# A change to a kernel

A Trainium2 kernel in raw Bass. Each change is traced through the code before it is run; then its result is given, and at the end why.

## The inputs

From the reference program:

~~~python
D_MODEL = 1024
BATCH = 1
SEQ = 1024
DEPTH = 1
GRID_W = 64
CTX_LEN = 256
D_MIX = D_MODEL
HG_WIDTH = D_MIX // 2
HG_HEAD_DIM = 128
HG_HEADS = HG_WIDTH // HG_HEAD_DIM
HG_EXPAND = 128
HG_KDIM = HG_HEADS * HG_EXPAND
POOL_WIDTH = D_MIX - HG_WIDTH
POOL_WINDOWS = (2, 4, 8, 16)
POOL_GROUP = POOL_WIDTH // len(POOL_WINDOWS)
IN_COLS = 2 * HG_KDIM + HG_KDIM + 2 * HG_WIDTH + POOL_WIDTH
CHUNK = 64
N_EXPERTS = 32
TOP_K = 4
D_FF = D_MODEL
SWIGLU_LIMIT = 7.0
SWIGLU_ALPHA = 1.702
MOE_BLOCK = 128
EPS = 1e-6
kernel_name = "hybrid_hgrn2_pool_moe_dit_block"
_drawn_inputs = setup_inputs
def setup_inputs(seed: int = 0) -> dict:
    key = jax.random.key(seed)
    ks = jax.random.split(key, 26)
    L, D, E, F = DEPTH, D_MODEL, N_EXPERTS, D_FF
    nrm = lambda k, s, sc: jax.random.normal(k, s, jnp.float32) * sc
    return {
        "x": nrm(ks[0], (BATCH, SEQ, D), 1.0),
        "c": nrm(ks[1], (BATCH, D), 1.0),
        "ctx": nrm(ks[2], (BATCH, CTX_LEN, D), 1.0),
        "c_ctx": nrm(ks[3], (D,), 1.0),
        "w_ada": nrm(ks[4], (L, D, 6 * D), 0.5 / math.sqrt(D)),
        "b_ada": nrm(ks[5], (L, 6 * D), 0.02),
        "g_pre_mix": 1.0 + nrm(ks[6], (L, D), 0.02),
        "g_post_mix": 1.0 + nrm(ks[7], (L, D), 0.02),
        "g_pre_ffn": 1.0 + nrm(ks[8], (L, D), 0.02),
        "g_post_ffn": 1.0 + nrm(ks[9], (L, D), 0.02),
        "w_in": nrm(ks[10], (L, D, IN_COLS), 1.0 / math.sqrt(D)),
        "w_out": nrm(ks[11], (L, D_MIX, D), 1.0 / math.sqrt(D_MIX)),
        "hgrn_lb_logits": nrm(ks[12], (L + 1, 2, HG_KDIM), 0.1),
        "hgrn_norm": 1.0 + nrm(ks[13], (L, HG_WIDTH), 0.02),
        "pool_w": nrm(ks[14], (L, len(POOL_WINDOWS), POOL_GROUP, POOL_GROUP), 1.0 / math.sqrt(POOL_GROUP)),
        "pool_scale": 1.0 + nrm(ks[15], (L, POOL_WIDTH), 0.1),
        "w_router": nrm(ks[16], (L, D, E), 1.0 / math.sqrt(D)),
        "b_router": nrm(ks[17], (L, E), 0.01),
        "w_gate": nrm(ks[18], (L, E, D, F), 1.0 / math.sqrt(D)),
        "b_gate": nrm(ks[19], (L, E, F), 0.01),
        "w_up": nrm(ks[20], (L, E, D, F), 1.0 / math.sqrt(D)),
        "b_up": nrm(ks[21], (L, E, F), 0.01),
        "w_down": nrm(ks[22], (L, E, F, D), 1.0 / math.sqrt(F)),
        "b_down": nrm(ks[23], (L, E, D), 0.01),
    }
def setup_inputs(seed=0):
    import zlib
    import numpy as np
    out = dict(_drawn_inputs(seed))
    spreads = {}
    factors = {'ctx': 6.955,
     'c_ctx': 8.0,
     'g_pre_mix': 3.838,
     'g_post_mix': 3.349,
     'g_post_ffn': 8.0,
     'hgrn_lb_logits': 8.0,
     'hgrn_norm': 5.713,
     'b_router': 3.001,
     'b_gate': 8.0,
     'b_up': 8.0,
     'b_down': 8.0}
    for name, (base, spread) in spreads.items():
        noise = np.random.default_rng([zlib.crc32(name.encode()), seed]).standard_normal(out[name].shape)
        drawn = base * np.exp(spread * noise) if base else spread * noise
        out[name] = __import__('jax').numpy.asarray(drawn.astype(out[name].dtype))
    for name, factor in factors.items():
        out[name] = (out[name] * factor).astype(out[name].dtype)
    return out
~~~

## The kernel

This version passes the check below. Parts that the changes do not touch are left out, as marked.

~~~python
import itertools
from contextlib import ExitStack
import concourse.bass as bass
from concourse import mybir
ALU = mybir.AluOpType
ACT = mybir.ActivationFunctionType
AX_X = mybir.AxisListType.X
F32 = mybir.dt.float32
BF16 = mybir.dt.bfloat16
U32 = mybir.dt.uint32
I32 = mybir.dt.int32
P = 128
KIB = 1024
EPS = 1e-6
SWIGLU_LIMIT = 7.0
SWIGLU_ALPHA = 1.702
TOP_K = 4
GRID_W = 64
WINDOWS = (2, 4, 8, 16)
PAD = max(WINDOWS) // 2
LEVELS = 7
BLOCK = 128
GROUP = 32
GROUPS = BLOCK // GROUP
def hybrid_block_kernel(nc, x, c, ctx_tok, c_ctx, w_ada, b_ada, g_pre_mix, g_post_mix, g_pre_ffn,
                        g_post_ffn, w_in, w_out, lb_logits, hgrn_norm, pool_w, pool_scale, w_router,
                        b_router, w_gate, b_gate, w_up, b_up, w_down, b_down, out):
    SEQ, D = x.shape[1], x.shape[2]
    CTX = ctx_tok.shape[1]
    KT = D // P
    TL, TC = SEQ // P, CTX // P
    NT, TOK = TL + TC, SEQ + CTX
    HG = hgrn_norm.shape[1]
    HEADS = HG // P
    NE = w_router.shape[2]
    GRID_H = SEQ // GRID_W
    NG = len(WINDOWS)
    HALF, QUARTER = D // 2, D // 4
    ITEMS = NE + TOP_K * SEQ // BLOCK - 1
    NTAB = ITEMS + 5
    NCOL = NE * SEQ // GROUP
    QW = 256
    NQ = D // QW
    with ExitStack() as st:
        def sem(name):
            return st.enter_context(nc.semaphore(name))
        def region(lo, hi):
            at = [16512 + int(lo * KIB)]
            def take(name, *shape, dt=F32, parts=P):
                n = 2 if dt == BF16 else 4
                for s in shape:
                    n *= s
                t = nc.alloc_sbuf_tensor_at(name, [parts, *shape], dt, offset=at[0])
                at[0] += (n + 31) // 32 * 32
                assert at[0] <= 16512 + hi * KIB, name
                return t
            return take
        ps = st.enter_context(nc.psum_tensor("ps", [P, 8, 512], F32))
        xn_dram = nc.dram_tensor("xn_rows", [SEQ + BLOCK, D], F32).ap()
        y_dram = nc.dram_tensor("y_rows", [SEQ + BLOCK, D], F32).ap()
        slot_dram = nc.dram_tensor("slot_rows", [GROUP * NCOL, 2], I32).ap()
# ... lines 62 to 93 left out
        wo_sb = region(0, 32)("w_out", KT, D)
        x1 = region(108, 140)("x1", TL, D)
        r = region(141, 165)
        hx2T = [r("hx2T0", KT, P), r("hx2T1", KT, P)]
        xn_t = [r("xn0", D), r("xn1", D)]
        gain = [None, r("gain_ffn", D)]
        gain[0] = r("gain_mix", D)
        bias_rows = region(185, 187)("bias_rows", 2, QUARTER)
        biasT = region(191, 193)("bias_t", 2 * KT, NE)
        wide_t = region(177, 181)("wide_t", D)
        b_dn = region(173, 177)("b_dn", D)
        wT = region(161, 162)("wT", TL // 4, P)
        r = region(149, 157)
        y0_sb = [r(f"y0_{b}", HALF) for b in range(4)]
        r = region(181, 185)
        y0_sb += [r(f"y0_{b}", HALF) for b in range(4, 6)]
        slot_tab = region(64, 72)("slot_tab", NCOL, 2, dt=I32)
        row_tab = region(169.5, 170.5)("row_tab", NCOL // GROUPS, dt=I32)
        r = region(104, 108)
        int_e, int_first = r("int_e", NTAB, dt=I32), r("int_first", NE, dt=I32)
        int_c, int_q = r("int_c", NTAB + 1, dt=I32), r("int_q", NTAB, dt=I32)
        int_last, int_n = r("int_last", NE, dt=I32), r("int_n", 8, dt=I32)
        tab_v, tab_c, tab_q = r("tab_v", NTAB), r("tab_c", NTAB), r("tab_q", NTAB)
        tab_w = r("tab_w", NTAB)
        cnt, end_e, is_it = r("cnt", NE), r("end_e", NE), r("is_it", NE)
        by_e = r("by_e", 3, NE)
        of_it, tab_it, first_it = r("of_it", 3), r("tab_it", 3), r("first_it", 2)
        tab_diag = r("tab_diag", 3, NTAB)
        r = region(165, 173)
        of_j = r("of_j", TOP_K, NE)
        oh_j = r("oh_j", TL, TOP_K, NE)
        logit, w_full = r("logit", TL, NE), r("w_full", TL, NE)
        mask_bf, cum_bf = r("mask_bf", TL, NE, dt=BF16), r("cum_bf", TL, NE, dt=BF16)
        r = region(187, 189)
        top_v, top_f = r("top_v", TL, 8), r("top_f", TL, TOP_K)
        top_i, w_sum = r("top_i", TL, 8, dt=U32), r("w_sum", TL)
        w_route = r("w_route", TL, TOP_K)
        w_j = r("w_j", TOP_K, NE)
        r = region(189, 191)
        many, of_e = r("many", NE, TL), r("of_e", 3, NE)
        slot_at, slot_row = r("slot_at", TL, TOP_K, dt=U32), r("slot_row", TL, TOP_K, 2, dt=I32)
        mask_f, pos_f = r("mask_f", NE), r("pos_f", TOP_K)
        r = region(0, 64)
        w_gu = r("w_gu_e", 2, KT, D)
        w_dn = region(72, 104)("w_down_e", KT, D)
        y_all = region(0, 32)("y_all", TL, D)
        r = region(141, 149)
        xg, xr = r("xg", GROUPS, QUARTER), r("xr", GROUPS, KT, GROUP)
        r = region(149, 157)
        hT, yrow = r("hT", GROUPS, KT, GROUP), r("yrow", D)
        sig_t = region(161, 165)("sig_t", GROUPS, KT, GROUP)
        xT = region(177, 181)("xT", KT, BLOCK)
        guT = region(181, 189)("gu_t", GROUPS, 2, KT, GROUP)
# ... lines 147 to 169 left out
        V_BADA, V_GPM, V_GQM, V_GPF, V_GQF, V_C, V_CC = 0, 48, 56, 64, 72, 80, 88
        V_NORM, V_SCALE, V_LB = 96, 100, 104
        chunks, units, homes = [], [], []
        def chunk(parts, new_units, home):
            for u in new_units:
                units.append((*u, len(chunks)))
            chunks.append((parts, len(units)))
            homes.append(home)
        def ring_home():
            return (len(chunks) - KT + 1) % 3
        def chunk_before(n):
            return max(m for m in range(n) if homes[m] == homes[n])
        def free_units(new_units):
            for u in new_units:
                units.append((*u, None))
# ... lines 185 to 188 left out
        def more_ada(count):
            for _ in range(count):
                n = rest_ada.pop(0)
                chunk([(w_ada, n * QW, QW)], [("a", n)], ring_home())
        def forgets(h):
            chunk([(w_in, HG + h * P, P), (w_in, 2 * HG + h * P, P)],
                  [("f", h, d, part) for d in range(2) for part in range(3)], ring_home())
        def queries(h):
            chunk([(w_in, h * P, P)], [("q", h, 0, part) for part in range(2)], ring_home())
        def values_and_ada(h, count):
            vals, home = len(chunks), ring_home()
            chunk([(w_in, 3 * HG + h * P, P), (w_in, 4 * HG + h * P, P)], [], home)
            for t in range(NT):
                units.append(("v", h, t, vals))
                if t >= NT - count:
                    n = rest_ada.pop(0)
                    chunk([(w_ada, n * QW, QW)], [("a", n)], (home + 1 + len(chunks) % 2) % 3)
            chunks[vals] = (chunks[vals][0], len(units))
            return home
        def last_ada(home):
            while rest_ada:
                n = rest_ada.pop(0)
                chunk([(w_ada, n * QW, QW)], [("a", n)], (home + 1 + len(chunks) % 2) % 3)
        def values(h):
            chunk([(w_in, 3 * HG + h * P, P), (w_in, 4 * HG + h * P, P)], [("v", h, t) for t in range(NT)],
                  ring_home())
        def pools_in(g2):
            chunk([(w_in, 5 * HG + g2 * QW, QW)], [("u", 2 * g2 + k, part) for k in range(2) for part in range(2)],
                  ring_home())
        def mixed(h):
            free_units([("t", h, half) for half in range(2)])
        def pooled(g2):
            free_units([("p", g, half) for g in (2 * g2, 2 * g2 + 1) for half in range(2)])
# ... lines 222 to 255 left out
        def after_unit(*u):
            return [w[:len(u)] for w in units].index(u) + 1
        SLOTS = LEVELS + 6
        COST = {"f": 7.0, "q": 7.0, "u": 7.0, "v": 3.5, "a": 1.5, "p": 1.8, "t": 1.2}
        def shared(lo, hi, n):
            total = sum(COST[units[u][0]] for u in range(lo, hi))
            out, at, done = [], lo, 0.0
            for s in range(n):
                start = at
                while at < hi and (s == n - 1 or done < total * (s + 1) / n - 0.5):
                    done += COST[units[at][0]]
                    at += 1
                out.append(range(start, at))
            return out
# ... lines 270 to 278 left out
        SCAN = [[TL, TL + 1, *range(TL - 1)], [TL + 1, TL, *range(TL - 1, 0, -1)]]
        BATCHES = [(d, lo, min(lo + 4, TL + 1)) for d in range(2) for lo in range(0, TL + 1, 4)]
        BOXES = ((0, 1), (2, 3), (), ())
        def state_slot(n):
            return TL if n == 0 else n - 1
        XPARTS = ((0, 4, 0), (4, 4, 0), (TL, TC, 1))
        XGROUPS = [(k, t0, nt, s) for t0, nt, s in XPARTS for k in range(KT)]
        X_ACT = [*range(KT), *range(2 * KT, 3 * KT, 2)]
        X_DVE = [*range(KT, 2 * KT), *range(2 * KT + 1, 3 * KT, 2)]
        X_UNITS = (range(0, 2), range(2, 5), range(5, n_ada_first))
        ROOT_YX = len(XPARTS) + HEADS
        YX_BANK = (3, 1)
        Y0_BANK = (4, 5, 2, 3)
        TAB_AT = (TL + 1) * NE
        FIN = ((0, 1), (1, 3), (3, 5), (5, 8))
        FIN_POOL = (2, 4, 6)
# ... lines 295 to 332 left out
        y_added = sem("y_added")
        fin_sq, fin_scaled, fin_dve, fin_pool, out_done = (
            sem(n) for n in ("fin_sq", "fin_scaled", "fin_dve", "fin_pool", "out_done"))
        Y_ZERO = 1
        W_GATE, W_UP, W_DOWN = (w[0].rearrange("e (k p) n -> e p k n", p=P) for w in (w_gate, w_up, w_down))
        def y0_buffer(n):
            return n % len(y0_sb), n // len(y0_sb)
        def rows_begun(eng, bs):
            for b in bs:
                eng.wait_ge(y0_out[b], 16 * sum(y0_buffer(n)[0] == b for n in range(2 * TL)))
        def last_item(eng):
            return eng.value_load(int_n[0:1, 0:1], min_val=NE - 1, max_val=ITEMS - 1)
        def item_before_last(eng):
            return eng.value_load(int_n[0:1, 1:2], min_val=NE - 2, max_val=ITEMS - 2)
        def item_expert(eng, m):
            if isinstance(m, int) and m == 0:
                return 0
            return eng.value_load(int_e[0:1, bass.ds(m, 1)], min_val=0, max_val=NE - 1)
        def rounds(eng):
            return eng.value_load(int_n[0:1, 2:3], min_val=NE + 2, max_val=ITEMS + 2)
        def item_column(eng, m):
            return eng.value_load(int_c[0:1, bass.ds(m + 1, 1)], min_val=0, max_val=NCOL - GROUPS)
        def item_pair(eng, m):
            return eng.value_load(int_q[0:1, bass.ds(m, 1)], min_val=0, max_val=4096 * NE + 8191)
        def last_item_of(eng, e):
            return eng.value_load(int_last[0:1, bass.ds(e, 1)], min_val=0, max_val=ITEMS - 1)
        def first_item_of(eng, e):
            return eng.value_load(int_first[0:1, bass.ds(e, 1)], min_val=0, max_val=ITEMS - 1)
        def rows_of(w, e, k):
            return w[bass.ds(e, 1), :, k, :].rearrange("o p n -> p (o n)")
        def apart(eng):
            eng.sem_inc(passed, 1)
        def cols(w):
            return w[0].rearrange("(k p) n -> p k n", p=P)
        def chunk_is_used(eng, n):
            eng.wait_ge(proj_psum, chunks[n][1])
        block = st.enter_context(nc.Block())
        @block.sync
        def _(sp):
            def ring_load(n):
                at = 0
                for w, col, width in chunks[n][0]:
                    sp.dma_start(ring[homes[n]][:, :, at:at + width],
                                 cols(w)[:, :, col:col + width]).then_inc(ring_in[homes[n]], 16)
                    at += width
            for k, (t0, nt, _) in enumerate(XPARTS):
                src = x[0] if t0 < TL else ctx_tok[0]
                lo = t0 % TL * P
                sp.dma_start(x_all[:, t0:t0 + nt, :], src[lo:lo + nt * P, :].rearrange("(t p) d -> p t d", p=P)
                             ).then_inc(x_in[k], 16)
            for n in range(KT):
                ring_load(n)
            for n in range(KT, KT + 2):
# ... lines 386 to 426 left out
            sp.wait_ge(tables, 1)
            n_last = last_item(sp)
            with sp.Fori(0, NE - 1) as e:
                last = last_item_of(sp, e)
                for k in range(KT):
                    sp.wait_ge(gu_used, last * KT + (k + 1))
                    sp.dma_start(w_gu[:, 0, k, :], rows_of(W_GATE, e + 1, k)).then_inc(gu_in[k], 16)
                    sp.dma_start(w_gu[:, 1, k, :], rows_of(W_UP, e + 1, k)).then_inc(gu_in[k], 16)
            sp.wait_ge(y_added, n_last * 16 + 16 * (Y_ZERO + 1))
            for t in range(TL):
                sp.dma_start(y_all[:, t, :], y_dram[t * P:(t + 1) * P, :]).then_inc(y_in[t], 16)
# ... lines 438 to 445 left out
        def _(pool):
            count = [0]
            def link(ins):
                count[0] += 1
                ins.then_inc(pool_chain, 1)
                pool.wait_ge(pool_chain, count[0])
            G = nc.gpsimd
# ... lines 453 to 479 left out
            for n, tabl in ((GRID_W, cnt_c), (GRID_H, cnt_r)):
                link(G.iota(cnt_t[:, 0:n], pattern=[[1, n]], base=0, channel_multiplier=0,
                            allow_small_or_imprecise_dtypes=True))
                for g, w in enumerate(WINDOWS):
                    link(G.tensor_scalar(tabl[:, g, :], cnt_t[:, 0:n], float(w // 2), float(n), ALU.add, ALU.min))
                    link(G.tensor_scalar(cnt_l[:, 0:n], cnt_t[:, 0:n], float(-(w // 2)), 0.0, ALU.add, ALU.max))
                    link(G.tensor_tensor(tabl[:, g, :], tabl[:, g, :], cnt_l[:, 0:n], ALU.subtract))
            G.iota(iota_e[:], pattern=[[1, NE]], base=0, channel_multiplier=0, allow_small_or_imprecise_dtypes=True)
# ... lines 488 to 494 left out
            for q in (3, 2, 1):
                link(G.affine_select(out=row_q[:], in_=row_q[:], compare_op=ALU.is_ge, fill=float(q - 1),
                                     base=-GROUP * q, pattern=[[0, GROUPS]], channel_multiplier=1))
            link(G.iota(spare[:], pattern=[[0, 1]], base=SEQ, channel_multiplier=1,
                        allow_small_or_imprecise_dtypes=True))
            link(G.iota(base_f[:], pattern=[[4 * GROUP, GROUPS]], base=4 * SEQ, channel_multiplier=4,
                        allow_small_or_imprecise_dtypes=True))
            link(G.tensor_scalar(row_q[:], row_q[:], float(1 - 4 * GROUP), None, ALU.mult))
            link(G.tensor_tensor(base_f[:], base_f[:], row_q[:], ALU.add))
            link(G.tensor_copy(base_row[:], base_f[:]))
# ... lines 505 to 511 left out
            def put_slots(t):
                pool.wait_ge(slots_found, t + 1)
                for j in range(TOP_K):
                    G.indirect_dma_start(slot_dram, bass.IndirectOffsetOnAxis(ap=slot_at[:, t, j:j + 1], axis=0),
                                         slot_row[:, t, j, :], None).then_inc(slots_put, 16)
            def spread_weights(t):
                link(G.tensor_tensor(w_j[:], oh_j[:, t], slot_row[:, t, :, 1:2].bitcast(F32).to_broadcast([P, TOP_K, NE]),
                                     ALU.mult))
                link(G.tensor_tensor(w_j[:, 0:2, :], w_j[:, 0:2, :], w_j[:, 2:4, :], ALU.add))
                G.tensor_tensor(w_full[:, t, :], w_j[:, 0, :], w_j[:, 1, :], ALU.add).then_inc(w_full_ready, 1)
                pool.wait_ge(w_full_ready, t + 1)
# ... lines 523 to 528 left out
            pool.wait_ge(tables, 1)
            n_last = last_item(pool)
            def gather_begun(m):
                if not (isinstance(m, int) and m < 1):
                    pool.wait_ge(xr_ready, m)
                    apart(pool)
                col = item_column(pool, m)
                G.tensor_tensor(idx_g[:], slot_tab[:, bass.ds(col, GROUPS), 0:1].rearrange("p s o -> p (s o)"),
                                base_row[:], ALU.add).then_inc(gidx_made, 1)
                pool.wait_ge(gidx_made, m + 1)
                apart(pool)
            def gather(g):
                G.indirect_dma_start(xg[:, g, :], None, xn_quarters,
                                     bass.IndirectOffsetOnAxis(ap=idx_g[:, g:g + 1].bitcast(U32), axis=0)
                                     ).then_inc(xg_in, 16)
            def scatter(m):
                col = item_column(pool, m)
                pool.wait_ge(y_added, m * 16 + 16 * Y_ZERO)
                apart(pool)
                G.tensor_copy(idx_s[:], row_tab[:, bass.ds(col >> 2, 1)]).then_inc(sidx_made, 1)
                pool.wait_ge(sidx_made, m + 1)
                pool.wait_ge(yr_ready, m + 3)
                pool.wait_ge(yv_ready, m + 3)
                apart(pool)
                G.indirect_dma_start(y_dram, bass.IndirectOffsetOnAxis(ap=idx_s[:].bitcast(U32), axis=0), yrow[:],
                                     None, compute_op=ALU.add).then_inc(y_added, 16)
# ... lines 555 to 560 left out
            n_before = item_before_last(pool)
            with pool.Fori(0, n_before) as i:
                gather_begun(i + 4)
                for g in range(GROUPS):
                    gather(g)
                scatter(i)
            scatter(n_before)
            scatter(n_last)
            pool.wait_ge(xg_in, n_last * (16 * GROUPS) + 3 * 16 * GROUPS)
            for t in FIN_POOL:
                pool.wait_ge(fin_scaled, t + 1)
                G.tensor_tensor(x1[:, t, :], x1[:, t, :], y_all[:, t, :], ALU.add).then_inc(fin_pool, 1)
        @block.scalar
        def _(act):
            A = nc.scalar
            count = [0]
            def link(ins):
                count[0] += 1
                ins.then_inc(act_chain, 1)
                act.wait_ge(act_chain, count[0])
            def root(n, lo, hi):
                act.wait_ge(var_ready, n + 1)
                A.activation(rs_s[:, lo:hi], rs_v[:, lo:hi], ACT.Sqrt).then_inc(root_ready, 1)
# ... lines 584 to 644 left out
            def squares(k):
                t0, nt, _ = XPARTS[k]
                act.wait_ge(x_in[k], 16)
                for t in range(t0, t0 + nt):
                    ins = A.activation(junk[:], x_all[:, t, :], ACT.Square, accum_out=ssq[:, t:t + 1])
                    if t < t0 + nt - 1:
                        link(ins)
                ins.then_inc(sq_done, 1)
                root(k, t0, t0 + nt)
            def turned(part):
                for g in X_ACT:
                    if g // KT != part:
                        continue
                    k, t0, nt, _ = XGROUPS[g]
                    act.wait_ge(xt0_psum, g + 1)
                    A.copy(hxT[:, k, t0 * P:(t0 + nt) * P], ps[:, 3 + g % 4, 0:nt * P]).then_inc(xt0_act, 1)
# ... lines 661 to 678 left out
            def mix_of_keys(h, lv):
                act.wait_ge(qk_ready, 16 * h + 2 * lv + 2)
                if h and lv == 0:
                    act.wait_ge(u_psum, 6 * h)
                w = 1 << lv
                for d in range(2):
                    last = A.copy(k_mix[:].rearrange("p (b two j) -> p b two j", two=2, j=w)[:, :, d, :],
                                  Kd[d][:, 0:SEQ].rearrange("p (b two j) -> p b two j", two=2, j=w)[:, :, d, :])
                last.then_inc(mix_keys, 1)
# ... lines 688 to 712 left out
            def transposed_tile(t):
                act.wait_ge(xt2_psum, t + 1)
                if t == 0:
                    act.wait_ge(fm_ready, 1)
                if t >= 2:
                    act.wait_ge(logit_psum, t - 1)
                for k in range(KT):
                    last = A.activation(hx2T[t % 2][:, k, :], ps[:, 5 + k // 4, (k % 4) * P:(k % 4 + 1) * P],
                                        ACT.Identity, bias=fm_q[:, 1, k:k + 1], scale=fm_q[:, 0, k:k + 1])
                last.then_inc(xt2_ready, 1)
            def exponents(t):
                act.wait_ge(top_diff, t + 1)
                A.activation(w_route[:, t, :], w_route[:, t, :], ACT.Exp, accum_out=w_sum[:, t:t + 1]
                             ).then_inc(top_exp, 1)
# ... lines 727 to 746 left out
            def weights_turned(t0, nt):
                act.wait_ge(wT_psum, t0 + nt)
                A.copy(wT[:, t0 // 4, :], ps[:, 6 + t0 // 4, 0:P]).then_inc(wT_ready, nt)
# ... lines 750 to 768 left out
            def rows_scaled(m):
                act.wait_ge(xr_ready, m + 1)
                for k in range(KT):
                    if not (isinstance(m, int) and m < 1):
                        act.wait_ge(gu_used, m * KT - (KT - 1 - k))
                        apart(act)
                    A.activation(xT[:, k, :].rearrange("p (g i) -> p g i", i=GROUP), xr[:, :, k, :], ACT.Identity,
                                 bias=fm[:, 1, k:k + 1], scale=fm[:, 0, k:k + 1]).then_inc(xT_ready, 1)
            def sigmoid(m):
                act.wait_ge(gate_ready, m + 1)
                A.activation(sig_t[:].rearrange("p g b i -> p g (b i)"),
                             guT[:, :, 0].rearrange("p g b i -> p g (b i)"), ACT.Sigmoid, scale=SWIGLU_ALPHA
                             ).then_inc(sig_ready, 1)
            def weighted_rows(n):
                col = item_column(act, n - 1)
                act.wait_ge(d_used, n * KT)
                act.wait_ge(y_added, n * 16)
                apart(act)
                for g in range(2):
                    for j in range(4):
                        js = slice(j * GROUP, (j + 1) * GROUP)
                        last = A.activation(yrow[g * GROUP:(g + 1) * GROUP, j * QUARTER:(j + 1) * QUARTER],
                                            ps[js, 4, g * QUARTER:(g + 1) * QUARTER], ACT.Copy,
                                            scale=slot_tab[js, bass.ds(col + g, 1), 1:2].bitcast(F32).rearrange(
                                                "p o s -> p (o s)"))
                last.then_inc(yr_ready, 1)
            act.wait_ge(tables, 1)
            act.wait_ge(slots_in, 16 * 4)
            n_last = last_item(act)
            act.sem_inc(yr_ready, 1)
            rows_scaled(0)
            rows_scaled(1)
            sigmoid(0)
            rows_begun(act, range(2, 4))
            with act.Fori(0, NE - 1) as e:
                first, last = first_item_of(act, e), last_item_of(act, e)
                with act.Fori(first, last + 1) as i:
                    weighted_rows(i)
                    rows_scaled(i + 2)
                    sigmoid(i + 1)
                for k in range(KT):
                    act.wait_ge(d_used, last * KT + (k + 1))
                    act.dma_start(w_dn[:, k, :], rows_of(W_DOWN, e + 1, k)).then_inc(dn_in[k], 16)
            with act.Fori(first_item_of(act, NE - 1), n_last + 1) as i:
                weighted_rows(i)
                rows_scaled(i + 2)
                sigmoid(i + 1)
            weighted_rows(n_last + 1)
            A.activation(rs_s[:, 0:1], rs_v[:, 0:1], ACT.Sqrt)
            for g, (lo, hi) in enumerate(FIN):
                for t in range(lo, hi):
                    act.wait_ge(y_in[t], 16)
                    A.activation(wide_t[:], y_all[:, t, :], ACT.Square, accum_out=ssq[:, t:t + 1]).then_inc(fin_sq, 1)
                    act.wait_ge(fin_sq, t + 1)
                root(ROOT_YX + 2 * TL + g, lo, hi)
        @block.vector
        def _(dve):
            V = nc.vector
            count = [0]
            def link(ins):
                count[0] += 1
                ins.then_inc(dve_chain, 1)
                dve.wait_ge(dve_chain, count[0])
            n_root = [0]
            def rsqrt(n, lo, hi, width):
                n = n_root[0]
                n_root[0] += 1
                c_ = slice(lo, hi)
                V.tensor_scalar(rs_v[:, c_], ssq[:, c_], 1.0 / width, EPS, ALU.mult, ALU.add).then_inc(var_ready, 1)
                dve.wait_ge(root_ready, n + 1)
                link(V.reciprocal(rs_s[:, c_], rs_s[:, c_]))
                link(V.tensor_tensor(rs_t[:, c_], rs_s[:, c_], rs_s[:, c_], ALU.mult))
                link(V.tensor_tensor(rs_t[:, c_], rs_t[:, c_], rs_v[:, c_], ALU.mult))
                link(V.tensor_scalar(rs_t[:, c_], rs_t[:, c_], -0.5, 1.5, ALU.mult, ALU.add))
                link(V.tensor_tensor(rstd[:, c_], rs_s[:, c_], rs_t[:, c_], ALU.mult))
# ... lines 844 to 853 left out
            def normed(k):
                t0, nt, _ = XPARTS[k]
                dve.wait_ge(sq_done, k + 1)
                rsqrt(k, t0, t0 + nt, D)
                for t in range(t0, t0 + nt):
                    V.tensor_scalar(x_all[:, t, :], x_all[:, t, :], rstd[:, t:t + 1], None, ALU.mult
                                    ).then_inc(xn_ready, 1)
            def turned(part):
                for g in X_DVE:
                    if g // KT != part:
                        continue
                    k, t0, nt, _ = XGROUPS[g]
                    dve.wait_ge(xt0_psum, g + 1)
                    V.tensor_copy(hxT[:, k, t0 * P:(t0 + nt) * P], ps[:, 3 + g % 4, 0:nt * P]).then_inc(xt0_dve, 1)
# ... lines 868 to 874 left out
            def bc(v, lo, n, m):
                return v[:, lo:lo + n].unsqueeze(2).to_broadcast([P, n, m])
            link(V.tensor_tensor(mod[:, 0:n2, :], ps[:, 7, 0:2 * n2].rearrange("p (n s) -> p n s", s=2),
                                 bc(vecT, V_BADA, n2, 2), ALU.add))
# ... lines 879 to 894 left out
            def gate_head(h):
                dve.wait_ge(o_ready, 2 * h + 2)
                rsqrt(len(XPARTS) + h, h * TL, (h + 1) * TL, P)
                for t in range(TL):
                    o = o_tok[:, t, :]
                    last = V.scalar_tensor_tensor(out=o, in0=o, scalar=rstd[:, h * TL + t:h * TL + t + 1],
                                                  in1=sig_g[:, t, :], op0=ALU.mult, op1=ALU.mult)
                    if t % 4 == 3:
                        last.then_inc(gated, 1)
            def blocks(v, h, half, lo=0, n=SEQ):
                return v[:, lo:lo + n].rearrange("p (b two j) -> p b two j", two=2, j=h)[:, :, half, :]
            def firsts(v, h, half, n):
                return v[:, 0:n].rearrange("p (b two j) -> p b two j", two=2, j=h)[:, :, half, 0:1].to_broadcast(
                    [P, n // (2 * h), h])
            def box_means(g):
# ... lines 910 to 947 left out
                link(V.tensor_tensor(m, a[:, o:o + GRID_H, :], a[:, o + k:o + k + GRID_H, :], ALU.add))
                link(V.tensor_tensor(m, m, cnt_r[:, g, :].unsqueeze(2).to_broadcast([P, GRID_H, GRID_W]), ALU.mult))
                link(V.tensor_tensor(m, m, cnt_c[:, g, :].unsqueeze(1).to_broadcast([P, GRID_H, GRID_W]), ALU.mult))
                link(V.tensor_tensor(ug, m, ug, ALU.subtract))
                dve.sem_inc(box_used, 1)
                yield
            for h in range(HEADS):
# ... lines 955 to 968 left out
                for half in range(2):
                    dve.wait_ge(diag_psum, 2 * h + half + 1)
                    V.copy_predicated(att[:, 4 * half:4 * half + 4, :],
                                      ident[:].bitcast(U32).unsqueeze(1).to_broadcast([P, 4, P]),
                                      ps[:, 5 + half, :].rearrange("p (c t) -> p c t", t=P)).then_inc(diag_put, 1)
                dve.wait_ge(diag_put, 2 * h + 2)
                for lv in range(LEVELS):
# ... lines 976 to 988 left out
                    for part in range(2):
                        V.copy_predicated(att[:, 4 * part:4 * part + 4, :],
                                          masks[:, lv, :].bitcast(U32).unsqueeze(1).to_broadcast([P, 4, P]),
                                          ps[:, 3 + part, :].rearrange("p (c t) -> p c t", t=P)).then_inc(lev_put, 1)
                    dve.wait_ge(qk_ready, 16 * h + 2 * lv + 4)
# ... lines 994 to 1020 left out
            link(V.scalar_tensor_tensor(out=fm[:, 0, :], in0=mod[:, 4 * KT:5 * KT, 0], scalar=1.0,
                                        in1=vecT[:, V_GPF:V_GPF + KT], op0=ALU.add, op1=ALU.mult))
            V.tensor_tensor(diag_t[:], ident[:].unsqueeze(1).to_broadcast([P, 2 * KT, P]),
                            gpost[:].rearrange("p a k -> p (a k)").unsqueeze(2).to_broadcast([P, 2 * KT, P]),
                            ALU.mult).then_inc(diag_ready, 1)
            gate_head(HEADS - 1)
# ... lines 1027 to 1033 left out
            def choose(t):
# ... lines 1035 to 1039 left out
                link(V.tensor_copy(top_f[:, t, :], top_i[:, t, 0:TOP_K]))
                link(V.tensor_tensor(oh_j[:, t], iota_e[:].unsqueeze(1).to_broadcast([P, TOP_K, NE]),
                                     top_f[:, t, :].unsqueeze(2).to_broadcast([P, TOP_K, NE]), ALU.is_equal))
                link(V.tensor_reduce(out=mask_f[:], in_=oh_j[:, t].rearrange("p j e -> p e j"), axis=AX_X, op=ALU.add))
                V.tensor_copy(mask_bf[:, t, :], mask_f[:]).then_inc(mask_ready, 1)
# ... lines 1045 to 1053 left out
            def place(t):
                dve.wait_ge(pos_psum, t + 1 if t < TL - 1 else TL + 1)
                V.tensor_tensor(of_j[:], oh_j[:, t], ps[:, 0, t * NE:(t + 1) * NE].unsqueeze(1).to_broadcast(
                    [P, TOP_K, NE]), ALU.mult).then_inc(slot_read, 1)
                dve.wait_ge(slot_read, t + 1)
# ... lines 1059 to 1067 left out
                V.scalar_tensor_tensor(out=slot_row[:, t, :, 0], in0=lo_j[:, t, :], scalar=-4.0,
                                       in1=tok_c[:, t:t + 1].to_broadcast([P, TOP_K]), op0=ALU.mult, op1=ALU.add)
                dve.wait_ge(top_exp, t + 1)
                link(V.reciprocal(w_sum[:, t:t + 1], w_sum[:, t:t + 1]))
# ... lines 1072 to 1090 left out
                                ALU.mult).then_inc(xn2_ready, 1)
                if t >= 2:
                    choose(t - 2)
                if t >= 3:
                    place(t - 3)
            choose(TL - 2)
            place(TL - 3)
            choose(TL - 1)
            place(TL - 2)
            place(TL - 1)
            link(V.tensor_copy(cnt[:], ps[:, 0, TL * NE:(TL + 1) * NE]))
            link(V.tensor_tensor(many[:], cnt[:].unsqueeze(2).to_broadcast([P, NE, TL]),
                                 slot_const[:, :, 1].unsqueeze(1).to_broadcast([P, NE, TL]), ALU.is_gt))
            link(V.tensor_reduce(out=by_e[:, 1, :], in_=many[:], axis=AX_X, op=ALU.add))
            link(V.tensor_scalar(by_e[:, 1, :], by_e[:, 1, :], 1.0, None, ALU.max))
            link(V.tensor_tensor_scan(end_e[:], ones[:, 0:NE], by_e[:, 1, :], 0.0, ALU.mult, ALU.add))
            link(V.tensor_tensor(by_e[:, 0, :], end_e[:], by_e[:, 1, :], ALU.subtract))
            link(V.scalar_tensor_tensor(out=is_it[:], in0=by_e[:, 1, :], scalar=float(-BLOCK), in1=cnt[:],
                                        op0=ALU.mult, op1=ALU.add))
            link(V.tensor_scalar(by_e[:, 2, :], is_it[:], float(-GROUP), None, ALU.is_le))
            for q in (2, 3):
                link(V.scalar_tensor_tensor(out=by_e[:, 2, :], in0=is_it[:], scalar=float(-q * GROUP),
                                            in1=by_e[:, 2, :], op0=ALU.is_le, op1=ALU.add))
            item = slot_const[:, 0, 0:1]
            link(V.tensor_scalar(is_it[:], end_e[:], item, None, ALU.is_le))
            link(V.tensor_reduce(out=tab_it[:, 0:1], in_=is_it[:], axis=AX_X, op=ALU.add))
            V.tensor_scalar(first_it[:, 1:2], tab_it[:, 0:1], float(NE - 1), None, ALU.is_le)
            link(V.tensor_scalar(tab_it[:, 0:1], tab_it[:, 0:1], float(NE - 1), None, ALU.min))
            link(V.scalar_tensor_tensor(out=is_it[:], in0=by_e[:, 0, :], scalar=item, in1=is_it[:], op0=ALU.is_le,
                                        op1=ALU.subtract))
            link(V.tensor_tensor(of_e[:], by_e[:], is_it[:].unsqueeze(1).to_broadcast([P, 3, NE]), ALU.mult))
            link(V.tensor_reduce(out=of_it[:], in_=of_e[:], axis=AX_X, op=ALU.add))
            link(V.tensor_scalar(of_it[:, 0:1], of_it[:, 0:1], -1.0, item, ALU.mult, ALU.add))
            link(V.tensor_scalar(first_it[:, 0:1], of_it[:, 0:1], 0.0, None, ALU.is_equal))
            link(V.tensor_tensor(of_it[:, 1:3], of_it[:, 1:3], first_it[:, 0:1].to_broadcast([P, 2]), ALU.mult))
            link(V.scalar_tensor_tensor(out=of_it[:, 0:1], in0=of_it[:, 0:1], scalar=-1.0, in1=of_it[:, 1:2],
                                        op0=ALU.add, op1=ALU.add))
            link(V.tensor_scalar(tab_it[:, 1:2], of_it[:, 0:1], float(GROUPS), None, ALU.mult))
            link(V.tensor_scalar(tab_it[:, 2:3], of_it[:, 2:3], -1.0, float(GROUPS), ALU.mult, ALU.add))
            link(V.tensor_tensor(tab_it[:, 2:3], tab_it[:, 2:3], first_it[:, 1:2], ALU.mult))
            V.tensor_tensor(tab_diag[:], ident[:, 0:NTAB].unsqueeze(1).to_broadcast([P, 3, NTAB]),
                            tab_it[:].unsqueeze(2).to_broadcast([P, 3, NTAB]), ALU.mult).then_inc(diag_tab, 1)
            link(V.tensor_scalar(end_e[:], end_e[:], -1.0, None, ALU.add))
            V.tensor_copy(int_first[:], by_e[:, 0, :])
            link(V.tensor_copy(int_last[:], end_e[:]))
            link(V.tensor_copy(int_n[:, 0:1], end_e[:, NE - 1:NE]))
            V.tensor_scalar(int_n[:, 1:2], end_e[:, NE - 1:NE], -1.0, None, ALU.add)
            link(V.tensor_scalar(int_n[:, 2:3], end_e[:, NE - 1:NE], 3.0, None, ALU.add))
            dve.wait_ge(tab_psum, 1)
            t_e, t_c, t_v = (ps[:, 0, TAB_AT + k * NTAB:TAB_AT + (k + 1) * NTAB] for k in range(3))
            V.tensor_copy(int_e[:], t_e)
            V.tensor_copy(tab_v[:], t_v)
            link(V.tensor_copy(tab_c[:], t_c))
            V.scalar_tensor_tensor(out=tab_q[:], in0=t_e, scalar=64.0, in1=tab_v[:], op0=ALU.mult, op1=ALU.add)
            V.scalar_tensor_tensor(out=tab_w[:], in0=t_e, scalar=512.0, in1=tab_v[:], op0=ALU.mult, op1=ALU.add)
            link(V.scalar_tensor_tensor(out=tab_c[:], in0=t_e, scalar=float(SEQ // GROUP), in1=tab_c[:], op0=ALU.mult,
                                        op1=ALU.add))
            V.tensor_scalar(int_c[:, 1:], tab_c[:], float(NCOL - GROUPS), None, ALU.min)
            V.tensor_scalar(int_c[:, 0:1], tab_c[:, 0:1], float(NCOL - GROUPS), None, ALU.min)
            link(V.tensor_scalar(tab_q[:], tab_q[:], 64.0 + 2 * 4096.0, None, ALU.add))
            V.tensor_copy(int_q[:, 0:2], tab_q[:, 0:2])
            V.scalar_tensor_tensor(out=int_q[:, 2:NTAB], in0=tab_w[:, 0:NTAB - 2], scalar=8.0, in1=tab_q[:, 2:NTAB],
                                   op0=ALU.mult, op1=ALU.add).then_inc(tables, 1)
            dve.wait_ge(tables, 1)
            def weighted_rows(m):
                col = item_column(dve, m)
                dve.wait_ge(d_used, m * KT + KT)
                dve.wait_ge(y_added, m * 16 + 16 * Y_ZERO)
                apart(dve)
                for g in range(2):
                    for j in range(4):
                        js = slice(j * GROUP, (j + 1) * GROUP)
                        last = V.tensor_scalar(
                            yrow[(2 + g) * GROUP:(3 + g) * GROUP, j * QUARTER:(j + 1) * QUARTER],
                            ps[js, 5, g * QUARTER:(g + 1) * QUARTER],
                            slot_tab[js, bass.ds(col + (2 + g), 1), 1:2].bitcast(F32).rearrange("p o s -> p (o s)"),
                            None, ALU.mult)
                last.then_inc(yv_ready, 1)
            def swiglu(m, lk):
# ... lines 1170 to 1178 left out
                g, u = (guT[:, :, w].rearrange("p g b i -> p g (b i)") for w in range(2))
                lk(V.tensor_tensor(both, both, biasT[:, :, bass.ds(e, 1)].unsqueeze(1).to_broadcast(
                    [P, GROUPS, 2 * KT, GROUP]), ALU.add))
                V.tensor_scalar(g, g, SWIGLU_LIMIT, None, ALU.min).then_inc(gate_ready, 1)
# ... lines 1183 to 1190 left out
            def rows_turned(m):
                dve.wait_ge(xg_in, m * (16 * GROUPS) + 16 * GROUPS)
                if not (isinstance(m, int) and m < 1):
                    dve.wait_ge(xT_ready, m * KT)
                V.transpose(xr[:].rearrange("p g b i -> p (g b i)"), xg[:].rearrange("p g c -> p (g c)")
                            ).then_inc(xr_ready, 1)
# ... lines 1197 to 1208 left out
            rows_turned(2)
            n_last = last_item(dve)
            base = count[0]
            LOOP_LINKS = 3
            with dve.Fori(0, n_last) as i:
                at = [0]
                def lk(ins):
                    at[0] += 1
                    ins.then_inc(dve_chain, 1)
                    dve.wait_ge(dve_chain, i * LOOP_LINKS + (base + at[0]))
                swiglu(i + 1, lk)
                rows_turned(i + 3)
                assert at[0] == LOOP_LINKS
            weighted_rows(n_last)
            dve.sem_inc(gu_evac, 2)
            dve.sem_inc(gate_ready, 1)
            done = n_last * LOOP_LINKS
            n_tail = [0]
            def lk(ins):
                n_tail[0] += 1
                ins.then_inc(dve_chain, 1)
                dve.wait_ge(dve_chain, done + (base + n_tail[0]))
# ... lines 1231 to 1248 left out
        def _(pe):
            T = nc.tensor
# ... lines 1251 to 1256 left out
            def ada_columns():
                if ada_open:
                    n, ai, ui = ada_open.pop()
                    pe.wait_ge(proj_evac, ui + 1)
                    for half in range(2):
                        nt = 2 * n + half
                        last = T.matmul(ps[:, 7, 2 * nt:2 * nt + 2], ada_rows[:, ai % 2, half * P:(half + 1) * P],
                                        row_sel[:], start=True, stop=True)
                    last.then_inc(ada_psum, 1)
# ... lines 1266 to 1323 left out
            def turn(part):
                for g in range(part * KT, (part + 1) * KT):
                    k, t0, nt, _ = XGROUPS[g]
                    if k == 0:
                        pe.wait_ge(xn_ready, t0 + nt)
                    if g >= 4:
                        left, by = (xt0_act, X_ACT) if g - 4 in X_ACT else (xt0_dve, X_DVE)
                        pe.wait_ge(left, by.index(g - 4) + 1)
                    for t in range(nt):
                        last = T.transpose(ps[:, 3 + g % 4, t * P:(t + 1) * P], x_all[:, t0 + t, k * P:(k + 1) * P],
                                           ident[:])
                    last.then_inc(xt0_psum, 1)
# ... lines 1336 to 1340 left out
            def queries_of_level(at, w):
                return bass.AP(Q2, at, [[2 * SEQ, P], [2 * w, P // (2 * w)], [SEQ + w, 2], [1, w]])
# ... lines 1343 to 1401 left out
            def yx(t, ks):
                for b in range(2):
                    for k in ks:
                        last = T.matmul(ps[:, YX_BANK[t % 2] + b, :], mixT[:, k, t * P:(t + 1) * P],
                                        wo_sb[:, k, b * 512:b * 512 + 512], start=k == KT - 1, stop=k == HEADS - 1)
                return last
            def turned_rows(t):
                pe.wait_ge(xn2_ready, t + 1)
                if t >= 1:
                    pe.wait_ge(xt2_ready, t)
                for k in range(KT):
                    last = T.transpose(ps[:, 5 + k // 4, (k % 4) * P:(k % 4 + 1) * P],
                                       xn_t[t % 2][:, k * P:(k + 1) * P], ident[:])
                last.then_inc(xt2_psum, 1)
            def logits(t):
                pe.wait_ge(xt2_ready, t + 1)
                if t >= 1:
                    pe.wait_ge(logit_read, t)
                lg = ps[:, 7, t * NE:(t + 1) * NE]
                for k in range(KT):
                    T.matmul(lg, hx2T[t % 2][:, k, :], wr_sb[:, k, :], start=k == 0, stop=False)
                T.matmul(lg, ones[0:1, :], br_sb[:], start=False, stop=True).then_inc(logit_psum, 1)
            def places(t):
                pe.wait_ge(mask_ready, t + 1)
                if t:
                    pe.wait_ge(slot_read, t)
                last = T.matmul(ps[:, 0, t * NE:(t + 1) * NE], upper_bf[:], mask_bf[:, t, :], start=True, stop=t == 0)
                if t:
                    pe.wait_ge(cum_ready, t)
                    last = T.matmul(ps[:, 0, t * NE:(t + 1) * NE], ones_bf[:], cum_bf[:, t - 1, :], start=False,
                                    stop=True)
                last.then_inc(pos_psum, 1)
            def weights_turned(t0, nt):
                pe.wait_ge(yx_used, TL)
                pe.wait_ge(xt2_ready, TL)
                pe.wait_ge(logit_read, TL)
                pe.wait_ge(w_full_ready, t0 + nt)
                T.transpose(ps[:, 6 + t0 // 4, 0:P], w_full[:, t0:t0 + nt, :].rearrange("p t e -> p (t e)"), ident[:]
                            ).then_inc(wT_psum, nt)
            def first_rows(t0):
                pe.wait_ge(wT_ready, t0 + 4)
                pe.wait_ge(b_dn_in, 16 * 4)
                for h in range(2):
                    for j in range(4):
                        n = 2 * t0 + 4 * h + j
                        if n >= 4:
                            pe.wait_ge(y0_ready, n - 3)
                        T.matmul(ps[:, Y0_BANK[n % 4], :], wT[j * NE:(j + 1) * NE, t0 // 4, :],
                                 b_dn[j * NE:(j + 1) * NE, h * HALF:(h + 1) * HALF], start=True, stop=True
                                 ).then_inc(y0_psum, 1)
            K_EARLY, K_LATE = [*range(KT - 1, HEADS - 1, -1), *range(HEADS - 1)], [HEADS - 1]
# ... lines 1453 to 1482 left out
            def gate_up(m, loaded, size):
                pe.wait_ge(gu_evac, m * 2)
                apart(pe)
                with pe.If(size > 2):
                    with pe.If(size == 4):
                        gate_up_of(m, loaded, (2, 3), False)
                    with pe.Else():
                        gate_up_of(m, loaded, (2,), False)
                with pe.If(size > 1):
                    gate_up_of(m, loaded, (0, 1), True)
                with pe.Else():
                    with pe.If(size > 0):
                        gate_up_of(m, loaded, (0,), True)
                    with pe.Else():
                        pe.sem_inc(gu_used, KT)
            def gate_up_of(m, loaded, groups, ends):
# ... lines 1499 to 1511 left out
            def down(n, loaded, size):
# ... lines 1513 to 1515 left out
                apart(pe)
                with pe.If(size > 2):
                    with pe.If(size == 4):
                        down_of(loaded, (2, 3), False)
                    with pe.Else():
                        down_of(loaded, (2,), False)
                with pe.If(size > 1):
                    down_of(loaded, (0, 1), True)
                with pe.Else():
                    with pe.If(size > 0):
                        down_of(loaded, (0,), True)
                    apart(pe)
            def down_of(loaded, groups, ends):
                for k in range(KT):
                    pe.wait_ge(dn_in[k], loaded)
                    for g in groups:
                        for j in range(4):
                            last = T.matmul(
                                ps[j * GROUP:(j + 1) * GROUP, 4 + g // 2, g % 2 * QUARTER:(g % 2 + 1) * QUARTER],
                                hT[:, g, k, :], w_dn[:, k, j * QUARTER:(j + 1) * QUARTER],
                                start=k == 0 and g % 2 == 0, stop=k == KT - 1, skip_group_check=True)
                    if ends:
                        last.then_inc(d_used, 1)
            pe.wait_ge(tables, 1)
            n_rounds = rounds(pe)
            pe.wait_ge(y0_ready, 2 * TL)
            with pe.Fori(0, n_rounds) as n:
                pair = item_pair(pe, n)
                down(n, (pair >> 12) * 16, (pair >> 3) & 7)
                gate_up(n, ((pair >> 6) & 63) * 32, pair & 7)
_INS = ["x", "c", "ctx", "c_ctx", "w_ada", "b_ada", "g_pre_mix", "g_post_mix", "g_pre_ffn", "g_post_ffn", "w_in",
        "w_out", "hgrn_lb_logits", "hgrn_norm", "pool_w", "pool_scale", "w_router", "b_router", "w_gate", "b_gate",
        "w_up", "b_up", "w_down", "b_down"]
def kernel(**inputs):
    import numpy as _np
    import concourse.bacc as _bacc
    from concourse import mybir as _mybir
    from concourse.bass_utils import run_bass_kernel_spmd as _run
    nc = _bacc.Bacc("TRN2", target_bir_lowering=False, num_devices=1)
    arrays, args = {}, []
    for name in _INS:
        a = _np.ascontiguousarray(inputs[name])
        arrays[f"in_{name}_dram"] = a
        args.append(nc.dram_tensor(f"in_{name}_dram", a.shape, _mybir.dt.from_np(a.dtype), kind="ExternalInput").ap())
    shape = tuple(inputs["x"].shape)
    args.append(nc.dram_tensor("out_0_dram", shape, _mybir.dt.from_np(_np.dtype("float32")),
# ... lines 1562 to 1566 left out
~~~

## The check

Each version is built for the chip and then run in the instruction-level simulator with its race detector on. The run must end, and the outputs must be finite and agree with the reference within bounds. A version can fail by a data race, a semaphore race, a deadlock, NaN or inf, wrong values, a read of memory that it has not written, or a refusal by the build. The simulator fills memory that was never written with NaN and refuses most reads of bytes that still belong to an earlier tile. The race detector takes semaphore waits and drains, with what follows from them, as order. Queue order serves between TensorE's matmuls and transposes, except in the row-tile case below; on another engine it does not order a compute instruction's write after an earlier compute instruction's read, whatever the distance. It also counts as data races, when nothing orders them, two engines on one PSUM bank and 32-partition quadrant, reads included; two matmuls from different row tiles of one tiling mode into one bank and quadrant; and two Pool instructions in which different Q7 cores both read or both write the same 16 partitions, the cores being counted from each operand's start partition. A wait on an engine's compute instruction covers its earlier compute instructions. Most reads of SBUF or PSUM bytes last written under another tensor's name are refused, padding included.

## Change 1, to the kernel above

~~~diff
--- before.py
+++ after.py
@@ -117,7 +117,7 @@
         tab_w = r("tab_w", NTAB)
         cnt, end_e, is_it = r("cnt", NE), r("end_e", NE), r("is_it", NE)
         by_e = r("by_e", 3, NE)
-        of_it, tab_it, first_it = r("of_it", 3), r("tab_it", 3), r("first_it", 2)
+        of_it, tab_it, last_it = r("of_it", 3), r("tab_it", 3), r("last_it", 2)
         tab_diag = r("tab_diag", 3, NTAB)
         r = region(165, 173)
         of_j = r("of_j", TOP_K, NE)
@@ -356,7 +356,7 @@
             return eng.value_load(int_q[0:1, bass.ds(m, 1)], min_val=0, max_val=4096 * NE + 8191)
         def last_item_of(eng, e):
             return eng.value_load(int_last[0:1, bass.ds(e, 1)], min_val=0, max_val=ITEMS - 1)
-        def first_item_of(eng, e):
+        def last_item_of(eng, e):
             return eng.value_load(int_first[0:1, bass.ds(e, 1)], min_val=0, max_val=ITEMS - 1)
         def rows_of(w, e, k):
             return w[bass.ds(e, 1), :, k, :].rearrange("o p n -> p (o n)")
@@ -801,7 +801,7 @@
             sigmoid(0)
             rows_begun(act, range(2, 4))
             with act.Fori(0, NE - 1) as e:
-                first, last = first_item_of(act, e), last_item_of(act, e)
+                first, last = last_item_of(act, e), last_item_of(act, e)
                 with act.Fori(first, last + 1) as i:
                     weighted_rows(i)
                     rows_scaled(i + 2)
@@ -809,7 +809,7 @@
                 for k in range(KT):
                     act.wait_ge(d_used, last * KT + (k + 1))
                     act.dma_start(w_dn[:, k, :], rows_of(W_DOWN, e + 1, k)).then_inc(dn_in[k], 16)
-            with act.Fori(first_item_of(act, NE - 1), n_last + 1) as i:
+            with act.Fori(last_item_of(act, NE - 1), n_last + 1) as i:
                 weighted_rows(i)
                 rows_scaled(i + 2)
                 sigmoid(i + 1)
@@ -1114,20 +1114,19 @@
             item = slot_const[:, 0, 0:1]
             link(V.tensor_scalar(is_it[:], end_e[:], item, None, ALU.is_le))
             link(V.tensor_reduce(out=tab_it[:, 0:1], in_=is_it[:], axis=AX_X, op=ALU.add))
-            V.tensor_scalar(first_it[:, 1:2], tab_it[:, 0:1], float(NE - 1), None, ALU.is_le)
+            V.tensor_scalar(last_it[:, 1:2], tab_it[:, 0:1], float(NE - 1), None, ALU.is_le)
             link(V.tensor_scalar(tab_it[:, 0:1], tab_it[:, 0:1], float(NE - 1), None, ALU.min))
             link(V.scalar_tensor_tensor(out=is_it[:], in0=by_e[:, 0, :], scalar=item, in1=is_it[:], op0=ALU.is_le,
                                         op1=ALU.subtract))
             link(V.tensor_tensor(of_e[:], by_e[:], is_it[:].unsqueeze(1).to_broadcast([P, 3, NE]), ALU.mult))
             link(V.tensor_reduce(out=of_it[:], in_=of_e[:], axis=AX_X, op=ALU.add))
             link(V.tensor_scalar(of_it[:, 0:1], of_it[:, 0:1], -1.0, item, ALU.mult, ALU.add))
-            link(V.tensor_scalar(first_it[:, 0:1], of_it[:, 0:1], 0.0, None, ALU.is_equal))
-            link(V.tensor_tensor(of_it[:, 1:3], of_it[:, 1:3], first_it[:, 0:1].to_broadcast([P, 2]), ALU.mult))
-            link(V.scalar_tensor_tensor(out=of_it[:, 0:1], in0=of_it[:, 0:1], scalar=-1.0, in1=of_it[:, 1:2],
-                                        op0=ALU.add, op1=ALU.add))
+            link(V.scalar_tensor_tensor(out=last_it[:, 0:1], in0=of_it[:, 0:1], scalar=1.0, in1=of_it[:, 1:2], op0=ALU.add,
+                                        op1=ALU.is_equal))
+            link(V.tensor_tensor(of_it[:, 2:3], of_it[:, 2:3], last_it[:, 0:1], ALU.mult))
             link(V.tensor_scalar(tab_it[:, 1:2], of_it[:, 0:1], float(GROUPS), None, ALU.mult))
             link(V.tensor_scalar(tab_it[:, 2:3], of_it[:, 2:3], -1.0, float(GROUPS), ALU.mult, ALU.add))
-            link(V.tensor_tensor(tab_it[:, 2:3], tab_it[:, 2:3], first_it[:, 1:2], ALU.mult))
+            link(V.tensor_tensor(tab_it[:, 2:3], tab_it[:, 2:3], last_it[:, 1:2], ALU.mult))
             V.tensor_tensor(tab_diag[:], ident[:, 0:NTAB].unsqueeze(1).to_broadcast([P, 3, NTAB]),
                             tab_it[:].unsqueeze(2).to_broadcast([P, 3, NTAB]), ALU.mult).then_inc(diag_tab, 1)
             link(V.tensor_scalar(end_e[:], end_e[:], -1.0, None, ALU.add))
~~~

### Trace

**Step 1. The hunks, in order.**
- Hunk 1: the two-column SBUF tensor `first_it` in region(104, 108) becomes `last_it`, with the same shape and place.
- Hunk 2: the helper `first_item_of`, which loads from `int_first`, is now `def last_item_of`. It stands directly below the existing `def last_item_of`, which loads from `int_last`.
- Hunk 3: in ACT's expert loop, `first, last` come from two calls of `last_item_of(act, e)`.
- Hunk 4: ACT's closing Fori starts at `last_item_of(act, NE - 1)`.
- Hunk 5: DVE's item tables. The short block moves from an expert's first item to its last. `of_it`, `tab_it` and `last_it` are touched, and one link is removed.

**Step 2. Hunks 1 and 5, names and bytes.** Is every `last_it` column written before it is read? Column 1 is written by `V.tensor_scalar(last_it[:, 1:2], tab_it[:, 0:1], ...)`. Column 0 is written by the new linked `scalar_tensor_tensor`. The next line reads column 0 after that link's wait. Column 1 is read in `tab_it[:, 2:3] * last_it[:, 1:2]`, many links later, and a wait on a later instruction covers the earlier write. All operands are fp32 SBUF columns at partition 0, so they are legal for VectorE. The unlinked read of `tab_it[:, 0:1]` before the `min` write has the same instructions and positions on both sides of the diff, so the edit adds no new pair there.

**Step 3. Hunk 5, arithmetic.** After `of_it[:, 0:1] * -1 + item`, column 0 holds r, the item's place inside its expert. Column 1 holds the block count and column 2 the groups to drop.
- Before: at r = 0, the block is 0 - 1 + count, which is the last one. For other r it is r - 1. The drop applies at r = 0.
- After: `(r + 1) == of_it[:, 1:2]` marks the last item. The drop is kept only there, and the column is 4r.

For 200 rows, count = 2 and cnt - 256 = -56. That satisfies `<= -32` only, so the drop is 1. Item r = 0 gets column 0 and 4 groups. Item r = 1 gets column 4 and 3 groups, covering rows 128 to 223. That is consistent. For count = 1, r = 0 is last, as needed.

Padding items select no expert, so r = item and count = 0. Then item + 1 equals 0 never, and the size is 4 * `last_it[:, 1:2]` = 0. Their column is clamped by `float(NCOL - GROUPS)`. The tables therefore stay valid, with `int_first` and `int_last` built from `by_e` and `end_e` as before.

**Step 4. Hunk 2, which function survives?** In Python the second `def last_item_of` in one scope rebinds the name. Every engine program is traced later, so each call returns `int_first[e]`. `int_last` is written but no printed line reads it any more. The value ranges 0 to ITEMS - 1 are the same, so no bound trips.

**Step 5. Is any expert longer than one item?** SEQ * TOP_K = 4096 routed rows over 32 experts average exactly 128 = BLOCK. Unless all 32 counts equal 128, some expert exceeds 128 and takes two or more items. With random `w_router` and a scaled `b_router`, equality is out of the question. Let e be the first such expert, with items f and f + 1. It is almost certainly below NE - 1 = 31.

**Step 6. SP's weight loads.** The lines are `last = last_item_of(sp, e)`, `sp.wait_ge(gu_used, last * KT + (k + 1))`, then `sp.dma_start(w_gu[:, 0, k, :], rows_of(W_GATE, e + 1, k))`.

Before, the threshold for k = 0 was (f+1)*8 + 1, after item f + 1 had used slice 0. Now it is f*8 + 1, met when item f has used slice 0. With f = 0 the numbers are 1 now against 9 before. For k = 7 they are 8 against 16.

PE's `gate_up(f + 1)` still has to multiply xT by w_gu slices 0 to 7 of expert e. Could another wait order that read and this DMA?
- PE waits on `gu_evac` at (f+1)*2, which is signalled by DVE and says nothing of SP's DMA.
- The loaded value passed in is `((pair >> 6) & 63) * 32`. It is built from `t_e` plus one, and so is the same for f and f + 1. `gu_in[k]` already reached it before item f, so it does not wait for the new load.
- SP has no wait on `gu_used` at f + 1 before this write.

The body of `gate_up_of` is partly left out. Its arguments, and the `gu_used` and `gu_in` protocol, show that it reads these slices and counts KT uses per item. The read at item f + 1 and the DMA write of expert e + 1 into the same slice are unordered, which is a data race. The DMA page of the Trainium skill gives completion semaphores as the ordering available, and none links this pair.

**Step 7. Does PE reach that read?** ACT ran `rows_scaled(f + 1)` in its trip for item f - 1, or in the prologue for f = 0 (`rows_scaled(1)`). Every earlier expert has one item, so nothing has been skipped yet. DVE and Pool loop over all items independently of `last_item_of`. Round f + 1 therefore runs.

**Step 8. Hunk 3, ACT's loop.** `Fori(first, last + 1)` now makes one trip per expert. For e it runs `weighted_rows(f)`, `rows_scaled(f + 2)` and `sigmoid(f + 1)`. Then it waits `d_used >= f*8 + k + 1` and overwrites `w_dn` with expert e + 1. Item f + 1 needs the old `w_dn` in round f + 3, which is a second race of the same kind.

**Step 9. The semaphores after that.** `yr_ready` is 1 from `sem_inc`, and `weighted_rows(n)` brings it to n + 2. `weighted_rows(f + 1)` is skipped, so it stays at f + 2. Pool's `scatter(f)` waits for f + 3. ACT's next trip is `weighted_rows(f + 2)`, which waits `y_added >= (f+2)*16`. Only `scatter(f)` lifts it from (f+1)*16 to that. Each waits on the other, so a deadlock follows.

**Step 10. Which is met first?** The skipped `weighted_rows(f + 1)` would come after `down` of item f. The `(pair >> 3) & 7` field puts that in round f + 2, since `int_q` from column 2 takes `tab_w` shifted by two. The w_gu conflict concerns round f + 1, and SP's write is released already in round f. Both accesses of the race precede the standstill.

**Step 11. Hunk 4.** The closing loop starts at the first item of expert 31, through the surviving definition, so it is correct in itself. It is not reached.

**Step 12. Weighing.** The table rewrite holds. The shadowed helper makes SP and ACT treat each expert's first item as its last. Ranked by time, the unordered overwrite of `w_gu` under PE's second item comes first, then the `w_dn` overwrite and the ACT and Pool deadlock. The forecast is a data race on `w_gu`, with a hang as the runner-up if the race were not reported on the spot.

Verdict before the run: it fails with a data race (chance of passing: 2 in 100).

### Result

The version failed with a data race.

~~~text
RaceCondition: Single-core race (core 0)
READ(w_gu_e_143) without proper synchronization with prior op WRITE(w_gu_e_143) that updates gu_in0 to 48, but this READ only waited on gu_in0 >= 32. The prior op is SDMA packets on HWDGE queue of SP (qSPDynamicHW) engines 0,1,2,3,4,5,6,7,8,9,10,11,12,13,14,15 (#116 on engine 0).
Prior Instruction I-407 :  SP DMACopy out=[dt.float32@w_gu_e_143_set:[[16384, 128], [1, 1024]], R64[SP_bcreg0_lo:SP_bcreg0_hi]] in=[dt.float32@in_w_gate_dram_set:R[SP_tmp_405][[1024, 128], [1, 1024]], R64[SP_bcreg0_lo:SP_bcreg0_hi]] queue=qSPDynamicHW mode=Copy oob_is_err=True cce_op=AluOpType.bypass single_packet=False ant_dge_precooked=True  update:S[gu_in0]+=16
Current Instruction I-7611 :  PE Matmult out=[dt.float32@ps_set:[[4096, 32], [1, 512]]] in=[dt.float32@w_gu_e_143_set:[[16384, 128], [8192, 2], [128, 8], [1, 32]], dt.float32@xT_151_set:[[1024, 128], [1, 32]]] start_tensor_calc=True stop_tensor_calc=False tile_size=(128, 32) tile_position=(0, 0) 
~~~

## Trying a fix

Step 6 found this, through step 4's shadowed name: 32 is PE's load count for expert 0, and 48 is SP's first load for expert 1, `w_gu[:, 0, 0, :]`. A repair must restore `first_item_of` and its two ACT calls, leaving `last_item_of` to read `int_last`.

~~~diff
--- before.py
+++ after.py
@@ -357,5 +357,5 @@
         def last_item_of(eng, e):
             return eng.value_load(int_last[0:1, bass.ds(e, 1)], min_val=0, max_val=ITEMS - 1)
-        def last_item_of(eng, e):
+        def first_item_of(eng, e):
             return eng.value_load(int_first[0:1, bass.ds(e, 1)], min_val=0, max_val=ITEMS - 1)
         def rows_of(w, e, k):
@@ -802,5 +802,5 @@
             rows_begun(act, range(2, 4))
             with act.Fori(0, NE - 1) as e:
-                first, last = last_item_of(act, e), last_item_of(act, e)
+                first, last = first_item_of(act, e), last_item_of(act, e)
                 with act.Fori(first, last + 1) as i:
                     weighted_rows(i)
@@ -810,5 +810,5 @@
                     act.wait_ge(d_used, last * KT + (k + 1))
                     act.dma_start(w_dn[:, k, :], rows_of(W_DOWN, e + 1, k)).then_inc(dn_in[k], 16)
-            with act.Fori(last_item_of(act, NE - 1), n_last + 1) as i:
+            with act.Fori(first_item_of(act, NE - 1), n_last + 1) as i:
                 weighted_rows(i)
                 rows_scaled(i + 2)
~~~

SP again waits for `gu_used` through an expert's last item, and ACT visits every item before it reloads `w_dn`, so both overwrites and the standstill of step 9 go. The table rewrite now runs to its end for the first time: its columns 4r reach at most 1020, the clamp, and the removed link is counted by `count[0]`. Stale rows of a short last block, handled in left-out lines, are the remaining small risk. Chance of passing: 93 in 100.

The patched version passed the check.

The pass confirms that with `int_last` loaded again no race, standstill or wrong value is met; the patched version was not run on a chip. The patch cures the fault, restores only the earlier order and keeps the table rewrite. One correction: "now runs to its end for the first time" is false, since PE's loop, where the race arose, starts after `pe.wait_ge(tables, 1)`. The closing `Fori` hunk was not tested alone.

## Why change 1 failed

The deciding rule comes from the check: between a DMA and an engine, a read must be ordered by waits or drains, or by what follows from them, after the write before it, and a write after the last read. The Trainium skill's DMA page names the full completion count as the sign that a DMA's data has landed. Before the change, the `int_last` threshold on `gu_used` was met only once an expert's last item had used the slice. On a chip, a later item could multiply by the next expert's weights, or a mix.

The trace in hindsight. The forecast was right. Step 4 decided it, with steps 5 and 6 giving the pair. Step 6 rested on the left-out body of `gate_up_of`; the message shows its read of `w_gu` and its wait. It also bears out that expert 0 has more than one item, so f = 0; which of its later items was reading is not printed. The `w_dn` race of step 8 and the standstill of step 9 were never reached, and step 8's read rests on left-out waits of `down`, which may hold PE back once `weighted_rows(f + 1)` is skipped; the patched version has neither, since `first` and `last` are loaded from different tables again. It keeps the whole rewrite of step 3, so its pass bears out that step's arithmetic on these inputs.

To carry over. When a change renames helpers in one scope, check that no name is defined twice by accident, and recompute with the surviving body every wait threshold and loop bound that comes from it.
